# A change to a kernel

A Trainium2 kernel in Tile. Each change is traced through the code before it is run; then its result is given, and at the end why.

## The inputs

From the reference program:

~~~python
D_MODEL = 1024
BATCH = 1
SEQ = 1024
DEPTH = 1
MIX_WIDTH = D_MODEL
POOL_WIDTH = MIX_WIDTH // 2
POOL_WINDOWS = (2, 4, 8, 16)
N_POOL_GROUPS = len(POOL_WINDOWS)
POOL_GROUP_DIM = POOL_WIDTH // N_POOL_GROUPS
RET_WIDTH = MIX_WIDTH - POOL_WIDTH
RET_HEADS = 4
RET_HEAD_DIM = RET_WIDTH // RET_HEADS
RET_CHUNK = 128
ROPE_BASE = 10000.0
IN_WIDTH = POOL_WIDTH + 4 * RET_WIDTH
D_FF = 2816
EPS = 1e-6
kernel_name = "macaron_pool_retention_hybrid"
_drawn_inputs = setup_inputs
def setup_inputs(seed: int = 0) -> dict:
    key = jax.random.key(seed)
    ks = jax.random.split(key, 20)
    f32 = jnp.float32
    def nrm(k, shape, fan_in):
        return jax.random.normal(k, shape, f32) * (fan_in ** -0.5)
    def gain(k, shape):
        return 1.0 + 0.05 * jax.random.normal(k, shape, f32)
    L = DEPTH
    return {
        "x": jax.random.normal(ks[0], (BATCH, SEQ, D_MODEL), f32),
        "ffn1_norm": gain(ks[1], (L, D_MODEL)),
        "ffn1_w1": nrm(ks[2], (L, D_MODEL, D_FF), D_MODEL),
        "ffn1_w3": nrm(ks[3], (L, D_MODEL, D_FF), D_MODEL),
        "ffn1_w2": nrm(ks[4], (L, D_FF, D_MODEL), D_FF),
        "mix_norm": gain(ks[5], (L, D_MODEL)),
        "w_in": nrm(ks[6], (L, D_MODEL, IN_WIDTH), D_MODEL),
        "pool_w": nrm(ks[7], (L, N_POOL_GROUPS, POOL_GROUP_DIM, POOL_GROUP_DIM), POOL_GROUP_DIM),
        "pool_scale": gain(ks[8], (L, POOL_WIDTH)),
        "ret_norm": gain(ks[9], (L, RET_WIDTH)),
        "w_out": nrm(ks[10], (L, MIX_WIDTH, D_MODEL), MIX_WIDTH),
        "ffn2_norm": gain(ks[11], (L, D_MODEL)),
        "ffn2_w1": nrm(ks[12], (L, D_MODEL, D_FF), D_MODEL),
        "ffn2_w3": nrm(ks[13], (L, D_MODEL, D_FF), D_MODEL),
        "ffn2_w2": nrm(ks[14], (L, D_FF, D_MODEL), D_FF),
        "final_norm": gain(ks[15], (D_MODEL,)),
    }
def setup_inputs(seed=0):
    import zlib
    import numpy as np
    out = dict(_drawn_inputs(seed))
    spreads = {}
    factors = {'ret_norm': 3.411, 'ffn2_norm': 3.474}
    for name, (base, spread) in spreads.items():
        noise = np.random.default_rng([zlib.crc32(name.encode()), seed]).standard_normal(out[name].shape)
        drawn = base * np.exp(spread * noise) if base else spread * noise
        out[name] = __import__('jax').numpy.asarray(drawn.astype(out[name].dtype))
    for name, factor in factors.items():
        out[name] = (out[name] * factor).astype(out[name].dtype)
    return out
~~~

## The kernel

This version passes the check below.

~~~python
from contextlib import ExitStack
from itertools import chain
import concourse.bass as bass
import concourse.tile as tile
from concourse import mybir
from concourse._compat import with_exitstack
F32 = mybir.dt.float32
F32R = mybir.dt.float32r
AF = mybir.ActivationFunctionType
ALU = mybir.AluOpType
PSUM = bass.MemoryType.PSUM
DRAM = bass.MemoryType.DRAM
P = 128
T = 1024
D = 1024
FF = 2816
NK = D // P
NF = FF // P
HT = 512
EPS = 1e-6
HEADS = 4
WINDOWS = (2, 4, 8, 16)
CHUNKS = [list(range(a, b)) for a, b in ((0, 4), (4, 10), (10, 16), (16, 22))]
U = 512
PAD = 16
@with_exitstack
def block(ctx, tc, a):
    nc = tc.nc
    const = ctx.enter_context(tc.tile_pool(name="const", bufs=1))
    wp = ctx.enter_context(tc.tile_pool(name="wp", bufs=3))
    up = ctx.enter_context(tc.tile_pool(name="up", bufs=1))
    rp = ctx.enter_context(tc.tile_pool(name="rp", bufs=1))
    pp = ctx.enter_context(tc.tile_pool(name="pp", bufs=8, space=PSUM))
    dp = ctx.enter_context(tc.tile_pool(name="dp", bufs=1, space=DRAM))
    ones = const.tile([P, P], F32R, name="ones")
    nc.vector.memset(ones.bitcast(F32), 1.0)
    cols = const.tile([P, 40], F32, name="cols")
    g_ffn1, g_mix, g_ffn2, g_fin = (cols[:, 8 * i:8 * i + 8] for i in range(4))
    g_ret, s_pool = cols[:, 32:36], cols[:, 36:40]
    invc = const.tile([P, 16], F32, name="invc")
    def ps(n=HT):
        t = pp.tile([P, HT], F32, name="ps", tag="ps")
        return t[:, :n]
    def split(src, hi, lo, lo_eng=None):
        nc.scalar.copy(hi, src)
        (lo_eng or nc.vector).tensor_tensor(out=lo, in0=src, in1=hi.bitcast(F32), op=ALU.subtract)
    early = {}
    def fetch(*key, into=None):
        if key not in early:
            raw = wp.tile([P, U], F32, name="raw", tag="raw")
            nc.sync.dma_start(out=raw, in_=a[key[0]][key[1:]])
            early[key] = into or tuple(wp.tile([P, U], F32R, name="w" + p, tag="w" + p) for p in "hl")
            split(raw, *early[key])
    def unit(*key, then=None):
        fetch(*key)
        if then:
            fetch(*then)
        return early.pop(key)
    def mm3(out, l, r, start, stop):
        (lh, ll), (rh, rl) = l, r
        nc.tensor.matmul(out, lh, rh, start=start, stop=False)
        nc.tensor.matmul(out, ll, rh, start=False, stop=False)
        nc.tensor.matmul(out, lh, rl, start=False, stop=stop)
    def cut(pair, *idx):
        return tuple(x[idx] for x in pair)
    def halves(n=2):
        return [slice(i * T // n, (i + 1) * T // n) for i in range(n)]
    HV = halves()
    class Norm:
        def __init__(self, tmp):
            self.tmp = tmp
            self.r = rp.tile([P, T], F32, name="r", tag="r")
        def add(self, x, sl, first):
            if first:
                nc.scalar.activation(self.r[:, sl], x, AF.Square)
                return
            sq = self.tmp.tile([P, HT], F32, name="sq", tag="t0", bufs=2)[:, :sl.stop - sl.start]
            nc.scalar.activation(sq, x, AF.Square)
            nc.vector.tensor_tensor(out=self.r[:, sl], in0=self.r[:, sl], in1=sq, op=ALU.add)
        def finish(self, sl, tmp=None):
            r = self.r[:, sl]
            s = (tmp or self.tmp).tile([P, HT], F32, name="rs", tag="t1", bufs=2)[:, :sl.stop - sl.start]
            for _ in rstd(r, D, r, s):
                pass
    def rstd(sq, n, r, s, eng=nc.vector):
        w = r.shape[-1]
        def t(tag, dt=F32):
            return rp.tile([P, HT], dt, name=tag, tag=tag)[:, :w]
        hi, lo = t("n0", F32R), t("n1", F32R)
        split(sq, hi, lo)
        yield
        o = ps(w)
        nc.tensor.matmul(o, ones, hi, start=True, stop=False)
        nc.tensor.matmul(o, ones, lo, start=False, stop=True)
        v = t("n2")
        nc.vector.tensor_scalar(out=v, in0=o, scalar1=1.0 / n, scalar2=EPS, op0=ALU.mult, op1=ALU.add)
        nc.scalar.activation(r, v, AF.Abs_reciprocal_sqrt)
        eng.tensor_tensor(out=s, in0=r, in1=r, op=ALU.mult)
        eng.tensor_tensor(out=s, in0=s, in1=v, op=ALU.mult)
        eng.tensor_scalar(out=s, in0=s, scalar1=-0.5, scalar2=1.5, op0=ALU.mult, op1=ALU.add)
        eng.tensor_tensor(out=r, in0=r, in1=s, op=ALU.mult)
    def u_tile(k, pool=up):
        return tuple(pool.tile([P, T], F32R, name=f"u{p}{k}", tag=f"u{p}{k}") for p in "hl")
    def scale_split(x, gain, hi, lo):
        nc.scalar.activation(hi, x, AF.Copy, scale=gain)
        nc.vector.scalar_tensor_tensor(
            out=lo, in0=x, scalar=gain, in1=hi.bitcast(F32), op0=ALU.mult, op1=ALU.subtract
        )
    def ffn(pool, x, u, r, w13, w2, norm, done, feed=None, after=None, last=False):
        keys, at, per = [], 0, U // P
        for fbs in CHUNKS:
            keys += [(w13, fb, w, kk) for fb in fbs for kk in range(2) for w in range(2)]
            keys += [(w2, at + i) for i in range(NK * len(fbs) // per)]
            at += NK * len(fbs) // per
        follow = dict(zip(keys, keys[1:] + [after]))
        def weights(*key):
            return unit(*key, then=follow[key])
        at = 0
        for ci, fbs in enumerate(CHUNKS):
            final = last and ci == len(CHUNKS) - 1
            g = {}
            for i, fb in enumerate(fbs):
                if last and i < 4:
                    g[fb] = u_tile(i)
                else:
                    g[fb] = tuple(pool.tile([P, T], F32R, name=f"g{p}{i}", tag=f"g{p}{i}") for p in "hl")
                acc = [[ps() for _ in HV] for _ in range(2)]
                for kk in range(2):
                    for w in range(2):
                        wu = weights(w13, fb, w, kk)
                        for k in range(4):
                            kb = 4 * kk + k
                            if feed and ci == i == w == 0:
                                feed(kb)
                            st = cut(wu, slice(None), slice(k * P, k * P + P))
                            for h, sl in enumerate(HV):
                                mm3(acc[w][h], st, cut(u[kb], slice(None), sl), kb == 0, kb == NK - 1)
                    if norm:
                        norm.pop(0)()
                for h, sl in enumerate(HV):
                    s = pool.tile([P, HT], F32, name="s", tag="t0", bufs=2)
                    b = pool.tile([P, HT], F32, name="b", tag="t1", bufs=2)
                    nc.vector.tensor_tensor(out=s, in0=acc[0][h], in1=r[:, sl], op=ALU.mult)
                    nc.scalar.activation(s, s, AF.Silu)
                    nc.vector.tensor_tensor(out=b, in0=acc[1][h], in1=r[:, sl], op=ALU.mult)
                    nc.gpsimd.tensor_tensor(out=b, in0=s, in1=b, op=ALU.mult)
                    split(b, *cut(g[fb], slice(None), sl))
            tiles = [(d, fb) for d in range(NK) for fb in fbs]
            kept = {}
            def down(i):
                if i in kept:
                    return kept[i]
                if not final:
                    return weights(w2, at + i)
                if i < 3:
                    return unit(w2, at + i, then=(w2, at + i + 1) if i < 2 else None)
                if i % 2:
                    kept["u"] = u_tile(*[(4,), (5,), (6,), (7,), (0, ux)][(i - 3) // 2])
                fetch(w2, at + i, into=cut(kept["u"], slice(None), slice((i - 3) % 2 * U, (i - 3) % 2 * U + U)))
                kept[i] = unit(w2, at + i)
                return kept[i]
            runs = [[HV[0]], [slice(512, 768)], [slice(768, 1024)]] if final else [HV]
            for ri, sls in enumerate(runs):
                for i, (d, fb) in enumerate(tiles):
                    if i % per == 0:
                        wu = down(i // per)
                    if fb == fbs[0]:
                        acc = [ps(sl.stop - sl.start) for sl in sls]
                    st = cut(wu, slice(None), slice(i % per * P, i % per * P + P))
                    for o, sl in zip(acc, sls):
                        mm3(o, st, cut(g[fb], slice(None), sl), fb == fbs[0], fb == fbs[-1])
                    if fb != fbs[-1]:
                        continue
                    for o, sl in zip(acc, sls):
                        nc.vector.scalar_tensor_tensor(
                            out=x[d][:, sl], in0=o, scalar=0.5, in1=x[d][:, sl], op0=ALU.mult, op1=ALU.add
                        )
                        if ci == len(CHUNKS) - 1:
                            done(d, sl)
                    if final and (ri > 0 and d == 3 or d == NK - 1 and ri == len(runs) - 1):
                        done(None, runs[ri - 1 if d == 3 else ri][0])
            at += NK * len(fbs) // per
    h_dram = dp.tile([NK, P, T], F32, name="h_dram", tag="h_dram")
    f1 = tc.tile_pool(name="f1", bufs=1, reuse_waits="tile")
    pool = f1.__enter__()
    x = [pool.tile([P, T], F32, name=f"x{k}", tag=f"x{k}") for k in range(NK)]
    u = [u_tile(k) for k in range(NK)]
    n1 = Norm(pool)
    nc.scalar.dma_start(out=cols, in_=a["cols"])
    for sl in HV:
        nc.sync.dma_start(out=x[0][:, sl], in_=a["x"][0, :, sl])
    for k in range(1, NK):
        nc.scalar.dma_start(out=x[k], in_=a["x"][k])
    nc.scalar.dma_start(out=invc, in_=a["invc"])
    def feed1(k):
        for sl in HV:
            scale_split(x[k][:, sl], g_ffn1[:, k:k + 1], u[k][0][:, sl], u[k][1][:, sl])
    def norm1():
        for k in range(NK):
            for sl in HV:
                n1.add(x[k][:, sl], sl, k == 0)
        n1.finish(HV[0])
    um = []
    nm = [None]
    def done1(d, sl):
        if not um:
            um.extend(u_tile(k) for k in range(NK))
            nm[0] = Norm(pool)
        nc.gpsimd.dma_start(out=h_dram[d, :, sl], in_=x[d][:, sl])
        scale_split(x[d][:, sl], g_mix[:, d:d + 1], um[d][0][:, sl], um[d][1][:, sl])
        nm[0].add(x[d][:, sl], sl, d == 0)
    ffn(pool, x, u, n1.r, "f1_w13", "f1_w2", [norm1, lambda: n1.finish(HV[1])], done1, feed1, ("w_t", 3, 0))
    f1.__exit__(None, None, None)
    u, r = um, nm[0].r
    cr = tc.tile_pool(name="cr", bufs=1, reuse_waits="tile", side="right")
    cpool = cr.__enter__()
    ma = tc.tile_pool(name="ma", bufs=1, reuse_waits="tile")
    pool = ma.__enter__()
    cat = [None] * 8
    cosr = pool.tile([P, T], F32, name="cosr")
    sinr = pool.tile([P, T], F32, name="sinr")
    rcol = const.tile([P, NK], F32, name="rcol")
    r_dram = dp.tile([1, T], F32, name="r_dram", tag="r_dram")
    blks = [("w_t", b, kk) for b in (3, 2, 1, 0, 4, 8, 12, 5, 9, 13, 6, 10, 14, 7, 11, 15) for kk in range(2)]
    follow = dict(zip(blks, blks[1:] + [("w_o", 0, 1)]))
    follow["w_t", 12, 1] = ("w_v", 0, 0)
    follow["w_t", 14, 1] = ("w_v", 1, 0)
    def proj(blk, evac):
        acc = [ps() for _ in HV]
        for kk in range(2):
            wu = unit("w_t", blk, kk, then=follow["w_t", blk, kk])
            for k in range(4):
                kb = 4 * kk + k
                st = cut(wu, slice(None), slice(k * P, k * P + P))
                for h, sl in enumerate(HV):
                    mm3(acc[h], st, cut(u[kb], slice(None), sl), kb == 0, kb == NK - 1)
                if kb < NK - 1:
                    yield
        for h, sl in enumerate(HV):
            evac(sl, acc[h])
        yield
    def run(gen, n=None):
        while n is None or n > 0:
            if next(gen, run) is run:
                return
            n = None if n is None else n - 1
    def proj_v(pair):
        vh = pool.tile([P, NK, 256], F32R, name="vh", tag="vh")
        vl = pool.tile([P, NK, 256], F32R, name="vl", tag="vl")
        for t0 in (0, 4):
            acc = [ps(256) for _ in range(4)]
            for q in range(4):
                last = ("w_t", 5 + 2 * pair, 0) if t0 else ("w_v", pair, 0)
                wu = unit("w_v", pair, q, then=("w_v", pair, q + 1) if q < 3 else last)
                for kb in (2 * q, 2 * q + 1):
                    rhs = cut(wu, slice(None), slice(kb % 2 * 256, kb % 2 * 256 + 256))
                    for i, o in enumerate(acc):
                        tb = t0 + i
                        mm3(o, cut(u[kb], slice(None), slice(tb * P, tb * P + P)), rhs, kb == 0, kb == NK - 1)
            for i, o in enumerate(acc):
                tb = t0 + i
                scale_split(o, rcol[:, tb:tb + 1], vh[:, tb], vl[:, tb])
        return vh, vl
    def rope(name):
        n = 2 if name == "q" else 1
        w, bufs = (HT, 3) if name == "q" else (T, 2)
        out = [
            tuple(pool.tile([P, w], F32R, name=name + p, tag=name + p, bufs=bufs) for p in "hl") for _ in range(n)
        ]
        def evac(sl, o):
            e = pool.tile([P, HT], F32, name="e", tag="t0", bufs=2)
            f = pool.tile([P, HT], F32, name="f", tag="t1", bufs=2)
            nc.vector.tensor_tensor(out=e, in0=o, in1=cosr[:, sl], op=ALU.mult)
            nc.scalar.copy(f[0:64], o[64:128])
            nc.scalar.copy(f[64:128], o[0:64])
            nc.gpsimd.tensor_tensor(out=f, in0=f, in1=sinr[:, sl], op=ALU.mult)
            nc.gpsimd.tensor_tensor(out=e, in0=e, in1=f, op=ALU.add)
            hi, lo = cut(out[0], slice(None), sl) if n == 1 else out[sl.start // HT]
            split(e, hi, lo)
        return out, evac
    def gate():
        sg = pool.tile([P, T], F32, name="sg", tag="sg", bufs=2)
        def evac(sl, o):
            nc.vector.tensor_tensor(out=sg[:, sl], in0=o, in1=r[:, sl], op=ALU.mult)
            nc.scalar.activation(sg[:, sl], sg[:, sl], AF.Silu)
        return sg, evac
    acc, parts, decs = {}, {}, {}
    def scores(hd, h, j):
        if hd not in decs:
            decs[hd] = pool.tile([P, T], F32, name="dec", tag="dec", bufs=1)
            nc.sync.dma_start(out=decs[hd], in_=a["decay"][hd])
        q, k = qs[hd][h], ks[hd][0]
        at = max(0, j * P - h * HT)
        n, off = HT - at, h * HT + at - j * P
        s = ps(n)
        mm3(s, cut(k, slice(None), slice(j * P, j * P + P)), cut(q, slice(None), slice(at, HT)), True, True)
        e = pool.tile([P, HT], F32, name="p", tag="t0", bufs=2)[:, :n]
        ph = pool.tile([P, HT], F32R, name="ph", tag="ph", bufs=2)[:, :n]
        pl = pool.tile([P, HT], F32R, name="pl", tag="pl", bufs=2)[:, :n]
        nc.vector.tensor_tensor(out=e, in0=s, in1=decs[hd][:, off:off + n], op=ALU.mult)
        split(e, ph, pl)
        parts[hd, h, j] = (ph, pl), at
    def values(hd, h, j):
        if j == 0:
            acc[hd, h] = ps()
        p, at = parts.pop((hd, h, j))
        vs = slice(hd % 2 * P, hd % 2 * P + P)
        mm3(acc[hd, h][:, at:], cut(vs_of[hd // 2], slice(None), j, vs), p, j == 0, j == 4 * h + 3)
    def close(hd, h):
        if h == 0:
            cat[4 + hd] = tuple(cpool.tile([P, T], F32R, name=f"c{p}{hd}") for p in "hl")
        sl, o = HV[h], acc.pop((hd, h))
        sq = pool.tile([P, HT], F32, name="osq", tag="t1", bufs=2)
        ro = pool.tile([P, HT], F32, name="ro", tag="ro", bufs=1)
        nc.scalar.activation(sq, o, AF.Square)
        yield from rstd(sq, P, ro, sq, nc.vector if hd == HEADS - 1 and h else nc.gpsimd)
        nc.vector.tensor_tensor(out=ro, in0=o, in1=ro, op=ALU.mult)
        nc.vector.scalar_tensor_tensor(
            out=ro, in0=ro, scalar=g_ret[:, hd:hd + 1], in1=sgs[hd][:, sl], op0=ALU.mult, op1=ALU.mult
        )
        split(ro, *cut(cat[4 + hd], slice(None), sl))
    pool_dram = dp.tile([4, P, T], F32, name="pool_dram", tag="pool_dram")
    wpu = unit("pool_w")
    def pool_in(gi):
        w = WINDOWS[gi]
        t = pool.tile([P, PAD + T], F32, name="pu", tag="vh")
        nc.vector.memset(t[:, 0:PAD], 0.0)
        out = []
        def evac(sl, o):
            nc.vector.tensor_tensor(out=t[:, PAD + sl.start:PAD + sl.stop], in0=o, in1=r[:, sl], op=ALU.mult)
            if sl is not HV[-1]:
                return
            cur, step = t, 1
            for lv in range(gi + 1):
                nxt = pool.tile([P, PAD + T], F32, name="pw", tag=("vl", "dec")[lv % 2])
                lo = 2 << lv
                nc.vector.tensor_tensor(
                    out=nxt[:, lo:], in0=cur[:, lo:], in1=cur[:, lo - step:PAD + T - step], op=ALU.add
                )
                cur, step = nxt, step * 2
            x, s = t[:, PAD:], cur[:, PAD:]
            nc.vector.tensor_tensor(out=s[:, :w], in0=s[:, :w], in1=invc[:, :w], op=ALU.mult)
            nc.vector.tensor_tensor(out=x[:, :w], in0=s[:, :w], in1=x[:, :w], op=ALU.subtract)
            nc.vector.scalar_tensor_tensor(
                out=x[:, w:], in0=s[:, w:], scalar=1.0 / w, in1=x[:, w:], op0=ALU.mult, op1=ALU.subtract
            )
            hi, lo = tuple(pool.tile([P, T], F32R, name="e" + p, tag="k" + p, bufs=2) for p in "hl")
            split(x, hi, lo)
            out.extend((hi, lo))
        return out, evac
    def pool_out(gi, e):
        for h, sl in enumerate(HV):
            o = ps()
            mm3(o, cut(wpu, slice(None), slice(gi * P, gi * P + P)), cut(e, slice(None), sl), True, True)
            s = pool.tile([P, HT], F32, name="po", tag="t0", bufs=2)
            nc.scalar.activation(s, o, AF.Copy, scale=s_pool[:, gi:gi + 1])
            nc.gpsimd.dma_start(out=pool_dram[gi, :, sl], in_=s)
    es = {}
    begun = []
    for n, gi in enumerate((3, 2, 1, 0)):
        es[gi], ev = pool_in(gi)
        begun.append(proj(gi, ev))
        run(begun[-1], NK - 1)
        if n < 2:
            nm[0].finish(HV[n], pool)
        if n > 0:
            run(chain(*begun))
            begun = []
        if n == 1:
            nc.sync.dma_start(out=cosr, in_=a["cos"])
            nc.sync.dma_start(out=sinr, in_=a["sin"])
            nc.gpsimd.tensor_tensor(out=cosr, in0=cosr, in1=r, op=ALU.mult)
            nc.gpsimd.tensor_tensor(out=sinr, in0=sinr, in1=r, op=ALU.mult)
            nc.sync.dma_start(out=r_dram, in_=r[0:1, :])
            nc.sync.dma_start(out=rcol, in_=r_dram.rearrange("o (c p) -> p (o c)", p=P))
    qs, ks, sgs, vs_of = {}, {}, {}, {}
    def heads_proj(hd):
        qs[hd], eq = rope("q")
        yield from proj(4 + hd, eq)
        ks[hd], ek = rope("k")
        yield from proj(8 + hd, ek)
        sgs[hd], eg = gate()
        yield from proj(12 + hd, eg)
    first = heads_proj(0)
    pool_out(3, es[3])
    run(first, NK)
    pool_out(2, es[2])
    run(first, NK)
    pool_out(1, es[1])
    run(first)
    vs_of[0] = proj_v(0)
    pool_out(0, es[0])
    wo = {}
    def w_out(d, kbs, then=None):
        if d not in wo:
            wo[d] = [ps() for _ in HV], {}
        acc, wus = wo[d]
        for kb in kbs:
            if kb // 4 != wus.get("at"):
                wus["at"], wus["w"] = kb // 4, unit("w_o", d, kb // 4, then=then if kb == kbs[-1] else None)
            st = cut(wus["w"], slice(None), slice(kb % 4 * P, kb % 4 * P + P))
            first = not wus.get("begun")
            wus["begun"] = True
            for h, sl in enumerate(HV):
                mm3(acc[h], st, cut(cat[kb], slice(None), sl), first, kb == kbs[-1] and kb == order[-1])
            yield
        wus.pop("at")
    order = (4, 5, 6, 0, 1, 2, 3, 7)
    def pool_back():
        for gi in range(4):
            cat[gi] = u_tile(gi)
            for sl in HV:
                raw = wp.tile([P, U], F32, name="raw", tag="raw")
                nc.sync.dma_start(out=raw, in_=pool_dram[gi, :, sl])
                split(raw, cat[gi][0][:, sl], cat[gi][1][:, sl])
                yield
    steps = [(hd, h, j) for hd in range(HEADS) for h in range(2) for j in range(4 * (h + 1))]
    closing = []
    scores(*steps[0])
    for i, (hd, h, j) in enumerate(steps):
        if h == j == 0:
            if hd < 3:
                fill = heads_proj(hd + 1)
            else:
                back = pool_back()
                fill = chain(w_out(0, order[:3]), w_out(1, order[:3]), w_out(0, order[3:7]), w_out(1, order[3:7]))
        if i + 1 < len(steps):
            scores(*steps[i + 1])
        run(fill, 2 if hd < 3 else 1)
        if hd == 3:
            run(back, 1)
        values(hd, h, j)
        for c in closing:
            run(c)
        closing = []
        if j == 4 * h + 3:
            closing.append(close(hd, h))
            run(closing[0], 1)
            if h:
                run(fill)
                if hd == 1:
                    vs_of[1] = proj_v(1)
    fill = w_out(2, order[:7])
    run(fill, 3)
    run(closing[0])
    run(fill)
    ma.__exit__(None, None, None)
    ux = ctx.enter_context(tc.tile_pool(name="ux", bufs=1, reuse_waits="tile"))
    f2 = ctx.enter_context(tc.tile_pool(name="f2", bufs=1, reuse_waits="tile"))
    y = [f2.tile([P, 2, T], F32, name=f"y{k}", tag=f"y{k}") for k in range(NK // 2)]
    x = [y[k // 2][:, k % 2] for k in range(NK)]
    for k in range(NK):
        nc.gpsimd.dma_start(out=x[k], in_=h_dram[k])
    u = [u_tile(k, ux if k < 4 else up) for k in range(NK)]
    n2 = Norm(f2)
    for d in range(NK):
        run(w_out(d, order[7:] if d < 3 else order, ("f2_w13", 0, 0, 0) if d == NK - 1 else None))
        for h, sl in enumerate(HV):
            nc.vector.tensor_tensor(out=x[d][:, sl], in0=wo[d][0][h], in1=x[d][:, sl], op=ALU.add)
            scale_split(x[d][:, sl], g_ffn2[:, d:d + 1], u[d][0][:, sl], u[d][1][:, sl])
            n2.add(x[d][:, sl], sl, d == 0)
    cr.__exit__(None, None, None)
    pool = ctx.enter_context(tc.tile_pool(name="f3", bufs=1, reuse_waits="tile", side="right"))
    nf = [None]
    def done2(d, sl):
        if nf[0] is None:
            nf[0] = Norm(pool)
        if d is not None:
            nf[0].add(x[d][:, sl], sl, d == 0)
            return
        nf[0].finish(sl)
        for k in range(NK):
            nc.vector.scalar_tensor_tensor(
                out=x[k][:, sl], in0=x[k][:, sl], scalar=g_fin[:, k:k + 1], in1=nf[0].r[:, sl],
                op0=ALU.mult, op1=ALU.mult,
            )
            if k % 2:
                nc.sync.dma_start(out=a["out"][k - 1:k + 1, :, sl].rearrange("k p t -> p k t"), in_=y[k // 2][:, :, sl])
    ffn(pool, x, u, n2.r, "f2_w13", "f2_w2", [lambda sl=sl: n2.finish(sl) for sl in HV], done2, last=True)
def _tables(np):
    f = np.float32
    half = 64
    inv = f(1.0) / (f(10000.0) ** (np.arange(0, P, 2, dtype=f) / f(P)))
    ang = np.arange(T, dtype=f)[:, None] * inv[None, :]
    cos, sin = np.cos(ang).astype(f).T, np.sin(ang).astype(f).T
    cos2 = np.concatenate([cos, cos], 0)
    sin2 = np.concatenate([-sin, sin], 0)
    lg = np.log1p(-np.exp2(f(-5.0) - np.arange(HEADS, dtype=f))).astype(f).astype(np.float64)
    rel = np.arange(T)[None, :] - np.arange(P)[:, None]
    dec = np.exp(lg[:, None, None] * np.maximum(rel, 0)[None]) * (rel >= 0)[None] * float(P) ** -0.5
    invc = np.tile((1.0 / np.arange(1, 17)).astype(f)[None], (P, 1))
    return cos2, sin2, dec.astype(f), invc
def _arrange(np, i):
    c = np.ascontiguousarray
    def lhs(w):
        k, n = w.shape
        return c(w.reshape(2, 4, P, n // P, P).transpose(3, 0, 2, 1, 4).reshape(n // P, 2, P, U))
    def w13(w1, w3):
        return c(np.stack([lhs(w1), lhs(w3)], 1))
    def w2(w):
        b = w.reshape(NF, P, NK, P)
        out = []
        for fbs in CHUNKS:
            t = b[fbs].transpose(2, 0, 1, 3).reshape(-1, P, P)
            out.append(t.reshape(-1, 4, P, P).transpose(0, 2, 1, 3).reshape(-1, P, U))
        return c(np.concatenate(out, 0))
    w_in = i["w_in"][0]
    pool, q, k, v, g = (w_in[:, 512 * j:512 * j + 512] for j in range(5))
    wt = np.concatenate([lhs(pool), lhs(q), lhs(k), lhs(g)], 0)
    wv = v.reshape(4, 2, P, 2, 256).transpose(3, 0, 2, 1, 4).reshape(2, 4, P, U)
    colv = lambda z: z.reshape(-1, P).T
    cols = np.concatenate(
        [colv(i[n]) for n in ("ffn1_norm", "mix_norm", "ffn2_norm", "final_norm", "ret_norm", "pool_scale")], 1
    )
    cos2, sin2, dec, invc = _tables(np)
    return {
        "x": c(i["x"][0].T.reshape(NK, P, T)),
        "cols": c(cols),
        "f1_w13": w13(i["ffn1_w1"][0], i["ffn1_w3"][0]),
        "f1_w2": w2(i["ffn1_w2"][0]),
        "w_t": c(wt),
        "w_v": c(wv),
        "pool_w": c(i["pool_w"][0].transpose(1, 0, 2).reshape(P, 512)),
        "w_o": lhs(i["w_out"][0]),
        "f2_w13": w13(i["ffn2_w1"][0], i["ffn2_w3"][0]),
        "f2_w2": w2(i["ffn2_w2"][0]),
        "cos": c(cos2),
        "sin": c(sin2),
        "decay": c(dec),
        "invc": c(invc),
    }
def kernel(**inputs):
    import numpy as np
    import concourse.bacc as bacc
    from concourse.bass_utils import run_bass_kernel_spmd
    arrays = _arrange(np, {n: np.asarray(v) for n, v in inputs.items()})
    nc = bacc.Bacc("TRN2", target_bir_lowering=False, num_devices=1)
    args = {
        n: nc.dram_tensor(f"in_{n}", v.shape, mybir.dt.from_np(v.dtype), kind="ExternalInput").ap()
        for n, v in arrays.items()
    }
    args["out"] = nc.dram_tensor("out_y", (NK, P, T), F32, kind="ExternalOutput").ap()
    with tile.TileContext(nc) as tc:
        block(tc, args)
    r = run_bass_kernel_spmd(nc, [{f"in_{n}": v for n, v in arrays.items()}], core_ids=[0])
    y = r.results[0]["out_y"]
    return np.ascontiguousarray(y.reshape(D, T).T).reshape(1, T, D)
~~~

## The check

Each version is built for the chip and then run in the instruction-level simulator with its race detector on. The run must end, and the outputs must be finite and agree with the reference within bounds. A version can fail by a data race, a semaphore race, a deadlock, NaN or inf, wrong values, a read of memory that it has not written, or a refusal by the build. The simulator fills memory that was never written with NaN and refuses most reads of bytes that still belong to an earlier tile. Tile gives a tile its slot at its first write; tiles of one tag take their slots in the order in which the code first writes them, while other ready work may be reordered; a deadlock over slots is found when the kernel is built. The race detector takes semaphore waits and drains, with what follows from them, as order. Queue order serves between TensorE's matmuls and transposes, except in the row-tile case below; on another engine it does not order a compute instruction's write after an earlier compute instruction's read, whatever the distance. It also counts as data races, when nothing orders them, two engines on one PSUM bank and 32-partition quadrant, reads included; two matmuls from different row tiles of one tiling mode into one bank and quadrant; and two Pool instructions in which different Q7 cores both read or both write the same 16 partitions, the cores being counted from each operand's start partition. A wait on an engine's compute instruction covers its earlier compute instructions. Most reads of SBUF or PSUM bytes last written under another tensor's name are refused, padding included.

## Change 1, to the kernel above

~~~diff
--- before.py
+++ after.py
@@ -33,7 +33,9 @@
     pp = ctx.enter_context(tc.tile_pool(name="pp", bufs=8, space=PSUM))
     dp = ctx.enter_context(tc.tile_pool(name="dp", bufs=1, space=DRAM))
     ones = const.tile([P, P], F32R, name="ones")
-    nc.vector.memset(ones.bitcast(F32), 1.0)
+    raw = wp.tile([P, U], F32, name="raw", tag="raw")
+    nc.vector.memset(raw[:, :P], 1.0)
+    nc.scalar.copy(ones, raw[:, :P])
     cols = const.tile([P, 40], F32, name="cols")
     g_ffn1, g_mix, g_ffn2, g_fin = (cols[:, 8 * i:8 * i + 8] for i in range(4))
     g_ret, s_pool = cols[:, 32:36], cols[:, 36:40]
@@ -115,6 +117,10 @@
         follow = dict(zip(keys, keys[1:] + [after]))
         def weights(*key):
             return unit(*key, then=follow[key])
+        if feed:
+            fetch(*keys[0])
+            feed(0)
+            follow[keys[0]] = None
         at = 0
         for ci, fbs in enumerate(CHUNKS):
             final = last and ci == len(CHUNKS) - 1
@@ -130,8 +136,8 @@
                         wu = weights(w13, fb, w, kk)
                         for k in range(4):
                             kb = 4 * kk + k
-                            if feed and ci == i == w == 0:
-                                feed(kb)
+                            if feed and ci == i == w == 0 and kb < NK - 1:
+                                feed(kb + 1)
                             st = cut(wu, slice(None), slice(k * P, k * P + P))
                             for h, sl in enumerate(HV):
                                 mm3(acc[w][h], st, cut(u[kb], slice(None), sl), kb == 0, kb == NK - 1)
@@ -187,12 +193,14 @@
     u = [u_tile(k) for k in range(NK)]
     n1 = Norm(pool)
     nc.scalar.dma_start(out=cols, in_=a["cols"])
-    for sl in HV:
-        nc.sync.dma_start(out=x[0][:, sl], in_=a["x"][0, :, sl])
-    for k in range(1, NK):
-        nc.scalar.dma_start(out=x[k], in_=a["x"][k])
     nc.scalar.dma_start(out=invc, in_=a["invc"])
+    nc.sync.dma_start(out=x[0][:, HV[0]], in_=a["x"][0, :, HV[0]])
     def feed1(k):
+        if k == 0:
+            nc.sync.dma_start(out=x[0][:, HV[1]], in_=a["x"][0, :, HV[1]])
+        for n in range(1, 3) if k == 0 else (2 * k + 1, 2 * k + 2):
+            if n < NK:
+                nc.sync.dma_start(out=x[n], in_=a["x"][n])
         for sl in HV:
             scale_split(x[k][:, sl], g_ffn1[:, k:k + 1], u[k][0][:, sl], u[k][1][:, sl])
     def norm1():
@@ -225,7 +233,7 @@
     follow = dict(zip(blks, blks[1:] + [("w_o", 0, 1)]))
     follow["w_t", 12, 1] = ("w_v", 0, 0)
     follow["w_t", 14, 1] = ("w_v", 1, 0)
-    def proj(blk, evac):
+    def proj(blk, evac, late=None):
         acc = [ps() for _ in HV]
         for kk in range(2):
             wu = unit("w_t", blk, kk, then=follow["w_t", blk, kk])
@@ -234,6 +242,8 @@
                 st = cut(wu, slice(None), slice(k * P, k * P + P))
                 for h, sl in enumerate(HV):
                     mm3(acc[h], st, cut(u[kb], slice(None), sl), kb == 0, kb == NK - 1)
+                if kb == 3 and late:
+                    late()
                 if kb < NK - 1:
                     yield
         for h, sl in enumerate(HV):
@@ -267,17 +277,20 @@
         out = [
             tuple(pool.tile([P, w], F32R, name=name + p, tag=name + p, bufs=bufs) for p in "hl") for _ in range(n)
         ]
+        todo = []
         def evac(sl, o):
-            e = pool.tile([P, HT], F32, name="e", tag="t0", bufs=2)
+            e = pool.tile([P, HT], F32, name="e", tag="e", bufs=2)
             f = pool.tile([P, HT], F32, name="f", tag="t1", bufs=2)
             nc.vector.tensor_tensor(out=e, in0=o, in1=cosr[:, sl], op=ALU.mult)
             nc.scalar.copy(f[0:64], o[64:128])
             nc.scalar.copy(f[64:128], o[0:64])
             nc.gpsimd.tensor_tensor(out=f, in0=f, in1=sinr[:, sl], op=ALU.mult)
             nc.gpsimd.tensor_tensor(out=e, in0=e, in1=f, op=ALU.add)
-            hi, lo = cut(out[0], slice(None), sl) if n == 1 else out[sl.start // HT]
-            split(e, hi, lo)
-        return out, evac
+            todo.append((e, cut(out[0], slice(None), sl) if n == 1 else out[sl.start // HT]))
+        def late():
+            for e, pair in todo:
+                split(e, *pair)
+        return out, evac, late
     def gate():
         sg = pool.tile([P, T], F32, name="sg", tag="sg", bufs=2)
         def evac(sl, o):
@@ -308,17 +321,21 @@
         mm3(acc[hd, h][:, at:], cut(vs_of[hd // 2], slice(None), j, vs), p, j == 0, j == 4 * h + 3)
     def close(hd, h):
         if h == 0:
-            cat[4 + hd] = tuple(cpool.tile([P, T], F32R, name=f"c{p}{hd}") for p in "hl")
+            if hd == HEADS - 1:
+                cat[4 + hd] = u_tile(7)
+            else:
+                cat[4 + hd] = tuple(cpool.tile([P, T], F32R, name=f"c{p}{hd}") for p in "hl")
         sl, o = HV[h], acc.pop((hd, h))
-        sq = pool.tile([P, HT], F32, name="osq", tag="t1", bufs=2)
-        ro = pool.tile([P, HT], F32, name="ro", tag="ro", bufs=1)
+        eng = nc.vector if hd == HEADS - 1 and h else nc.gpsimd
+        sq, y, ro = (pool.tile([P, HT], F32, name=n, tag=n, bufs=1) for n in ("sq", "y", "ro"))
         nc.scalar.activation(sq, o, AF.Square)
-        yield from rstd(sq, P, ro, sq, nc.vector if hd == HEADS - 1 and h else nc.gpsimd)
-        nc.vector.tensor_tensor(out=ro, in0=o, in1=ro, op=ALU.mult)
         nc.vector.scalar_tensor_tensor(
-            out=ro, in0=ro, scalar=g_ret[:, hd:hd + 1], in1=sgs[hd][:, sl], op0=ALU.mult, op1=ALU.mult
+            out=y, in0=o, scalar=g_ret[:, hd:hd + 1], in1=sgs[hd][:, sl], op0=ALU.mult, op1=ALU.mult
         )
-        split(ro, *cut(cat[4 + hd], slice(None), sl))
+        yield from rstd(sq, P, ro, sq, eng)
+        eng.tensor_tensor(out=y, in0=y, in1=ro, op=ALU.mult)
+        yield
+        split(y, *cut(cat[4 + hd], slice(None), sl))
     pool_dram = dp.tile([4, P, T], F32, name="pool_dram", tag="pool_dram")
     wpu = unit("pool_w")
     def pool_in(gi):
@@ -375,12 +392,12 @@
             nc.sync.dma_start(out=rcol, in_=r_dram.rearrange("o (c p) -> p (o c)", p=P))
     qs, ks, sgs, vs_of = {}, {}, {}, {}
     def heads_proj(hd):
-        qs[hd], eq = rope("q")
+        qs[hd], eq, late = rope("q")
         yield from proj(4 + hd, eq)
-        ks[hd], ek = rope("k")
-        yield from proj(8 + hd, ek)
+        ks[hd], ek, late_k = rope("k")
+        yield from proj(8 + hd, ek, late)
         sgs[hd], eg = gate()
-        yield from proj(12 + hd, eg)
+        yield from proj(12 + hd, eg, late_k)
     first = heads_proj(0)
     pool_out(3, es[3])
     run(first, NK)
@@ -405,7 +422,7 @@
                 mm3(acc[h], st, cut(cat[kb], slice(None), sl), first, kb == kbs[-1] and kb == order[-1])
             yield
         wus.pop("at")
-    order = (4, 5, 6, 0, 1, 2, 3, 7)
+    order = (4, 5, 0, 1, 2, 3, 6, 7)
     def pool_back():
         for gi in range(4):
             cat[gi] = u_tile(gi)
@@ -423,26 +440,25 @@
                 fill = heads_proj(hd + 1)
             else:
                 back = pool_back()
-                fill = chain(w_out(0, order[:3]), w_out(1, order[:3]), w_out(0, order[3:7]), w_out(1, order[3:7]))
+                fill = chain(*(w_out(d, kbs) for kbs in (order[:2], order[2:7]) for d in range(2)))
         if i + 1 < len(steps):
             scores(*steps[i + 1])
         run(fill, 2 if hd < 3 else 1)
         if hd == 3:
-            run(back, 1)
+            run(back, 2)
         values(hd, h, j)
-        for c in closing:
-            run(c)
-        closing = []
+        closing = [(due + 2, c) if due == i and not run(c, 1) else (due, c) for due, c in closing]
         if j == 4 * h + 3:
-            closing.append(close(hd, h))
-            run(closing[0], 1)
+            closing = [(i + 2, close(hd, h))] + [c for c in closing if c[0] > i]
+            run(closing[0][1], 1)
             if h:
                 run(fill)
                 if hd == 1:
                     vs_of[1] = proj_v(1)
     fill = w_out(2, order[:7])
-    run(fill, 3)
-    run(closing[0])
+    for _, c in reversed(closing):
+        run(fill, 3)
+        run(c)
     run(fill)
     ma.__exit__(None, None, None)
     ux = ctx.enter_context(tc.tile_pool(name="ux", bufs=1, reuse_waits="tile"))
@@ -451,7 +467,7 @@
     x = [y[k // 2][:, k % 2] for k in range(NK)]
     for k in range(NK):
         nc.gpsimd.dma_start(out=x[k], in_=h_dram[k])
-    u = [u_tile(k, ux if k < 4 else up) for k in range(NK)]
+    u = [u_tile(k, up if 4 <= k < 7 else ux) for k in range(NK)]
     n2 = Norm(f2)
     for d in range(NK):
         run(w_out(d, order[7:] if d < 3 else order, ("f2_w13", 0, 0, 0) if d == NK - 1 else None))
~~~

### Trace

1. The hunks in order.
   - `ones`: now a copy from a `raw` slot (wp, 3 bufs).
   - `ffn`: `fetch(*keys[0])`, `feed(0)` and `follow[keys[0]] = None` come before the loop; inside it, `feed(kb + 1)`.
   - x loads: moved into `feed1`, on the sync queue; `invc` is loaded earlier.
   - `proj`: a `late` hook after kb 3.
   - `rope`: new tag "e" (2 bufs); the splits move into `late`.
   - `close`: tags sq, y, ro (1 buf each); `cat[7]` becomes `u_tile(7)`; an extra yield.
   - `heads_proj`: passes the hooks on.
   - `order`, `fill`, `back` and the `closing` schedule change.
   - `u[7]` moves to `ux`.

2. `ones`. `nc.vector.memset(raw[:, :P], 1.0)` fills exactly the 128 columns that `nc.scalar.copy(ones, raw[:, :P])` reads. All of `ones` is written, in its own dtype, before any `rstd`. The rest of `raw` is never read, and the slot's next tile waits for the copy. No fault.

3. Feed by hand.
   - `feed(0)` loads the second half of x[0], then x[1] and x[2], and splits x[0].
   - kb=0 calls feed(1), which loads 3 and 4. kb=1 calls feed(2): 5 and 6. kb=2 calls feed(3): 7, while 8 is dropped by `if n < NK`. kb=3 calls feed(4), which loads nothing.
   - `norm.pop(0)()` runs `norm1` after kk=0 and reads all eight x tiles. x[7] was issued at kb=2, so each has a writer.
   - kb 4..6 call feed(5..7). u[kb] is always written one trip before `mm3` reads it. u[7] is written at kb=6.
   - `then=None` for the first key only drops a prefetch, since `unit` calls `fetch(*key)` itself. The second key is fetched when it is used.

4. `late`: is q or k read before its delayed split?
   - Each `proj` gives 8 yields. The q split comes on yield 12 of `heads_proj` and the k split on yield 20.
   - With 2 yields a step, these are local steps 5 and 9. The next head's first `scores` is called at local step 11, before that step's `run(fill, 2)`, when 22 yields are done. Both splits are written by then.
   - The gate finishes on yield 24, or in `run(fill)`, before `close` of its own head reads `sgs`.
   - For head 0, `run(first)` completes everything.
   Each `todo` holds two tiles and is drained once.

5. Slots for these tiles.
   - "e" has 2 bufs. The two q tiles are read by the split at step 5, and the k tiles are first written at the end of the k projection, step 7. No cycle.
   - "qh" has 3 bufs. The next head's second half takes the slot of this head's h=0 tile, whose last read is `scores(hd, 0, 3)`, called at local step 2. Free by step 5.
   - "kh" has 2 bufs, shared with es. ks[0] is first written in the gate projection, after `pool_out(1)` in the code; es[1] frees that slot. This is later than before, so no new wait points backwards.

6. `close` operands. y reads PSUM `o` on VectorE with SBUF `sgs`, one PSUM tensor input, and writes fp32 to SBUF. `eng.tensor_tensor(out=y, in0=y, in1=ro)` touches SBUF only, so GpSimd is legal, and all its operands start at partition 0.
   Could ScalarE's Square and VectorE's y read the same bank together? The Trainium skill's PSUM page counts read against read as a collision. Both access one tile, and Tile serializes a same-bank pair of different engines within a tensor. That closes it.
   Algebraically, (o·g·sg)·r equals the old product.

7. The closing schedule. `run` returns None, so `not run(c, 1)` is true and due becomes due + 2.
   - Closes start at i=3, 11, 15, 23, 27, 35, 39, 47, all odd.
   - For the first, stage 0 is at 3, stage 1 at 5, the final split at 7, and later calls meet an exhausted generator.
   - The one from 11 runs at 13 and 15. Its split at 15 comes before `close(1,0)` starts in the same trip.
   - No due value stays at or below i, because every entry due at i has advanced, so the filter `c[0] > i` drops nothing live.
   - sq, y, ro and n0..n2 therefore never have two open owners in the code's order.
   - At 47 only the newest close is live; it is the first entry, so `reversed` reaches it last. The exhausted ones merely let `fill` run earlier, and the last `run(c)` finishes it before `ma.__exit__`.

8. Head 3 reads.
   - i=36..39 do d=0 and d=1 over kb 4,5. `pool_back`, two yields a step, writes cat[0] at 36 up to cat[3] at 39.
   - i=40 reads cat[0] first, and cat[3] at 43.
   - cat[6] belongs to head 2, whose last close starts at 35 and splits at 39. It is read at 44.
   - cat[5] was finished at 27.
   - cat[7] is only in `order[7:]` or at the end of `order`, after both halves are written.
   Every write comes before its read.

9. Weights. The prefetched `("w_o", 0, 1)` matches kb=4, 4//4=1. In order[2:7], kb 0..3 use block 0 and kb=6 refetches block 1. For d=7, kb=6 triggers `unit` with `then=None`, so the f2 prefetch is lost. `unit` fetches that key on use, so only time changes. `stop` still falls on kb=7, and the `begun` flag keeps one start per d.

10. PSUM at the end: wo[0..2] take 6 banks, acc(3,1) one and the `rstd` output one, 8 of 8. acc is now freed by Square and y, before the `rstd` matmul. No new hold.

11. `cat[7] = u_tile(7)` in `up`. um[7] was last read in head 3's projections, finished by `run(fill)` at i=35. The first write comes at i=43. The next `u_tile(7)` in `up` is the final `down` cache, long after `w_out` reads cat[7]; u[7] is now in `ux`, so nothing waits on cat[7] in a circle.

12. Space in the mix phase.
   - ma gains e 4096 + sq 2048 + y 2048 = 8192 bytes. cr loses one pair, 2 × 4096 = 8192. The net is zero, so the near-full total of about 206.8 KiB is unchanged.
   - During `w_out`, ux gains 8192 and cr loses 8192.
   - In FFN 2, a first reading would charge f3 with twelve g tiles. That is wrong: `last and i < 4` puts four pairs in `up`, leaving 4 tiles plus 8 KiB, so 24 KiB.
   - In KiB: const 0.75 + wp 18 + up 64 + rp 10 + ux 40 + f2 40 + f3 24 = about 196.8, under the roughly 208 usable on the skill's SBUF page.

13. Weighing. No fault was found. The riskiest new access is head 3's `w_out` reading cat[0] at i=40; it is closed by `run(back, 2)`, which has written cat[0..3] by i=39. Next is the delayed k split, closed by yield 20 falling before the 22 done when the next head's `scores` runs. The residual doubt is slot order under the scheduler. A pass is expected.

Verdict before the run: it passes the check (chance of passing: 88 in 100).

### Result

The version passed the check.

## Why change 1 passed

A near version read memory that it had not written, or went out of bounds:

~~~text
RuntimeError: Attempt to read data for sbuf tensor ch2_7121 (id: 970) accessed memory that's uninitialized
~~~

From that version to this one:

~~~diff
--- before.py
+++ after.py
@@ -423,5 +423,5 @@
             yield
         wus.pop("at")
-    order = (4, 5, 6, 0, 1, 2, 3, 7)
+    order = (4, 5, 0, 1, 2, 3, 6, 7)
     def pool_back():
         for gi in range(4):
@@ -441,10 +441,10 @@
             else:
                 back = pool_back()
-                fill = chain(w_out(0, order[:3]), w_out(1, order[:3]), w_out(0, order[3:7]), w_out(1, order[3:7]))
+                fill = chain(*(w_out(d, kbs) for kbs in (order[:2], order[2:7]) for d in range(2)))
         if i + 1 < len(steps):
             scores(*steps[i + 1])
         run(fill, 2 if hd < 3 else 1)
         if hd == 3:
-            run(back, 1)
+            run(back, 2)
         values(hd, h, j)
         closing = [(due + 2, c) if due == i and not run(c, 1) else (due, c) for due, c in closing]
~~~

The most exposed spot is the read of head 2's closed output, `cat[6]`, in head 3's output projection. `close(2, 1)` starts at i=35. The line `closing = [(due + 2, c) if due == i and not run(c, 1) else (due, c) for due, c in closing]` advances it at 37 and makes its final split at 39, after that trip's `run(fill, ...)`.

In the near version, `order = (4, 5, 6, 0, 1, 2, 3, 7)` with `w_out(0, order[:3])` reaches kb=6 at i=38, one trip before the second half is written. The message fits: `ch2` is the hi tile of `cat[6]`, uninitialized. That the unwritten half is the second is likely, since the first was split at 31.

The new `order = (4, 5, 0, 1, 2, 3, 6, 7)` with `order[:2], order[2:7]` moves the kb=6 read to 44. It also reads kb=3 at 43. With `run(back, 1)` the second half of `cat[3]` would be written in trip 43 after the fill (not run), so `run(back, 2)`, done at 39, is needed too.

The unchanged kernel kept the old order safely because `for c in closing: run(c)` finished that close at 36. The deciding rule, write before read in code order, comes from the code and the message.

The trace in hindsight. The forecast was right. Step 8 decided it: split at 39, kb=6 read at 44. Step 7 supplied the stage counts; both recount.

Step 13 is true that `run(back, 2)` writes `cat[0]` before "head 3's `w_out` reading cat[0] at i=40", but it picks the wrong access as the riskiest. One advance a trip would already finish `cat[0]` at 37. The half that needs the second advance is the second half of `cat[3]`, read at 43, and the near version's failure was at `cat[6]`.

The pass settles the doubt about slot order under the scheduler for this build, and shows that the pools fit; it does not confirm the exact space sum. It settles nothing about a chip.

To carry over. When a producer's stages are spread over more loop trips, list the trip of its last write beside the trip of each consumer's first read, including the order inside one trip. Do the same for every producer whose consumer a reordering moves earlier.
